# A change to a kernel

A Trainium2 kernel in raw Bass. Each change is traced through the code before it is run; then its result is given, and at the end why.

## The inputs

From the reference program:

~~~python
D_MODEL = 1024
BATCH = 1
SEQ = 512
DEPTH = 1
HEAD_DIM = 64
DIL_GROUPS = ((128, 1), (512, 4), (2048, 16))
DIL_HEADS_PER_GROUP = 4
N_DIL_HEADS = DIL_HEADS_PER_GROUP * len(DIL_GROUPS)
N_SB_HEADS = 8
DIL_WIDTH = N_DIL_HEADS * HEAD_DIM
DIL_OUT_WIDTH = DIL_HEADS_PER_GROUP * HEAD_DIM
SB_WIDTH = N_SB_HEADS * HEAD_DIM
D_FF = 4 * D_MODEL
BLOCK = 128
RMS_EPS = 1e-6
NEG_INF = -1e30
IN_COLS = 3 * DIL_WIDTH + 3 * SB_WIDTH + 2 * D_MODEL
SPLITS = (DIL_WIDTH, 2 * DIL_WIDTH, 3 * DIL_WIDTH,
          3 * DIL_WIDTH + SB_WIDTH, 3 * DIL_WIDTH + 2 * SB_WIDTH, 3 * DIL_WIDTH + 3 * SB_WIDTH,
          3 * DIL_WIDTH + 3 * SB_WIDTH + D_MODEL)
CHUNK = 64
N_META = 16
EPS = 1e-6
POOL_WIDTH = 512
POOL_GROUPS = 4
POOL_GROUP_DIM = POOL_WIDTH // POOL_GROUPS
POOL_WINDOWS = (2, 4, 8, 16)
GLA_HEADS = 4
GLA_DK = 64
GLA_DV = 128
GLA_KEY = GLA_HEADS * GLA_DK
GLA_VAL = GLA_HEADS * GLA_DV
GLA_GATE_RANK = 16
GLA_TAU = 16.0
D_FF_2 = 4 * D_MODEL
def setup_inputs(seed=0):
    out = dict(first_inputs(seed))
    for name, value in second_inputs(seed + 1).items():
        if name != "x":
            out[name + "_2"] = value
    return out
def setup_inputs(seed=0):
    import zlib
    import numpy as np
    out = dict(_drawn_inputs(seed))
    spreads = {}
    factors = {'norm_mix_g': 4.122,
     'b_gate': 8.0,
     'b_gate_2': 3.797,
     'gla_norm_2': 4.107,
     'norm_mlp_g': 4.287}
    for name, (base, spread) in spreads.items():
        noise = np.random.default_rng([zlib.crc32(name.encode()), seed]).standard_normal(out[name].shape)
        drawn = base * np.exp(spread * noise) if base else spread * noise
        out[name] = __import__('jax').numpy.asarray(drawn.astype(out[name].dtype))
    for name, factor in factors.items():
        out[name] = (out[name] * factor).astype(out[name].dtype)
    return out
~~~

## The kernel

This version passes the check below. Parts that the changes do not touch are left out, as marked.

~~~python
from contextlib import ExitStack
import concourse.bass as bass
from concourse import mybir
F32 = mybir.dt.float32
F32R = mybir.dt.float32r
I32 = mybir.dt.int32
BF16 = mybir.dt.bfloat16
U32 = mybir.dt.uint32
ALU = mybir.AluOpType
ACT = mybir.ActivationFunctionType
AX_X = mybir.AxisListType.X
P = 128
DM = 1024
# ... lines 14 to 17 left out
ONE, ALL, REAL = 1, 2, 3
HALF2 = S2 // 2
DH = 64
# ... lines 21 to 25 left out
HB = 256
# ... lines 27 to 31 left out
CH, NCH = 64, 9
PADL = NCH * CH
# ... lines 34 to 36 left out
LEVELS = (64, 32, 16, 8, 4, 2)
# ... lines 38 to 47 left out
T2_MLP = T2_OUT + 8
T_END = T2_MLP + 16 * CHUNKS
N_MIX, N_MERGE, N_MLP, N_HID = 0, 8, 16, 24
N2_MIX = N_HID + 8
N2_POOL, N2_PM, N2_O, N2_M, N2_FFN = N2_MIX + 8, N2_MIX + 12, N2_MIX + 16, N2_MIX + 20, N2_MIX + 28
N2_HID = N2_FFN + 8
def staged(n):
    return n + 1 - sum(KT for n0 in (N_MIX, N_MLP, N2_MIX, N2_FFN) if n0 < n)
def make_loads():
    loads, t = [], 0
    def add(name, at, kt, slabs):
        nonlocal t
        loads.append((name, at, kt, slabs, t))
        t += slabs
    def wide(name, base, tiles, kt=KT):
        n = 2 * KT // kt
        for i in range(0, tiles, n):
            add(name, base + i * P, kt, n)
    wide("w_in", 0, 18)
    wide("w_in", 3 * DIL_W + 3 * SB_W, 8)
    wide("w_in", 3 * DIL_W, 12)
    wide("w_in", 3 * DIL_W + 3 * SB_W + DM, 8)
    wide("w_up_dil", 0, 8, 2)
    wide("w_up_sb", 0, 8, 4)
    wide("w_out", 0, 8)
    assert t == T_MLP
    first_mlp = len(loads)
    for c in range(CHUNKS):
        wide("mlp_in", c * DM, 8)
        for i in range(4):
            add("mlp_out", (c, i), KT, 2)
    assert t == T2
    wide("w_in_2", 768, 2)
    add("w_in_2", 2048, KT, 1)
    wide("w_in_2", 512, 2)
    wide("w_in_2", 0, 4)
    wide("w_in_2", 1024, 4)
    wide("w_in_2", 1536, 4)
    add("pool_mix", 0, 4, 1)
    for i in range(0, 8, 2):
        add("w_in_2", 2064 + i * P, KT, 2)
        add("pool_out", i * P, 4, 2)
    wide("w_in_2", 2064 + DM, 8)
    wide("gla_out", 0, 8, 4)
    wide("w_out_2", 0, 8)
    assert t == T2_MLP
    second_mlp = len(loads)
    for c in range(CHUNKS):
        wide("mlp_in_2", c * DM, 8)
        for i in range(4):
            add("mlp_out_2", (c, i), KT, 2)
    return loads, first_mlp, second_mlp
def make_between():
    between = {t: [] for t in range(T2, T2_MLP)}
    between[T2_LR + 1] += [("gate_up",)]
    between[T2_LR + 2] += [("decay",)]
# ... lines 104 to 110 stand in the diff
            between[t] += [("unit_d", y)]
# ... lines 112 to 118 stand in the diff
    assert t <= T2_GY + 8
    between[T2_GY + 7] += [("kv", 0)]
    between[T2_GY + 8] += [("kv", 1)]
    for j in range(2):
        t = T2_GY + 11 + 4 * j
        between[t] += [("o_mm", j)]
        between[t + 1] += [("o_sq", j)]
        between[t + 2] += [("o_scale", j)]
        between[t + 3] += [("o_norm", 2 * j)]
        between[t + 5] += [("o_norm", 2 * j + 1)]
    return between
def build(nc, d):
    loads, first_mlp, second_mlp = make_loads()
    between = make_between()
    slab = {}
    for p, (_, _, kt, n, t) in enumerate(loads):
        for i in range(n):
            slab[t + i] = (p, i, kt, n)
    def weight_view(name, at, kt, cols):
        if name == "pool_mix":
            return d["w_pool_mix_2"][0].rearrange("g c e -> c g e")
        if name in ("mlp_out", "mlp_out_2"):
            c, i = at
            w = d["w_mlp_out" if name == "mlp_out" else "w_ff2_2"][0]
            return w[c * DM:(c + 1) * DM, i * 256:(i + 1) * 256].rearrange("(k p) n -> p k n", p=P)
        w = d[{"w_in": "w_in", "w_up_dil": "w_up_dil", "w_up_sb": "w_up_sb", "w_out": "w_out",
               "mlp_in": "w_mlp_in", "w_in_2": "w_in_2", "pool_out": "w_pool_out_2",
               "gla_out": "w_gla_out_2", "w_out_2": "w_out_2", "mlp_in_2": "w_ff1_2"}[name]][0]
        return w[:, at:at + cols].rearrange("(k p) n -> p k n", p=P)
    ctx = ExitStack()
    with ctx:
        def sb(name, shape, dt=F32):
            return ctx.enter_context(nc.sbuf_tensor(name, shape, dt))
        def sem(name):
            return ctx.enter_context(nc.semaphore(name))
        X = sb("X", [P, KT, S2])
        AA, BB = sb("AA", [P, 2, KT, S2], F32R), sb("BB", [P, 2, KT, S2], F32R)
        Ah, Al, Bh, Bl = AA[:, 0], AA[:, 1], BB[:, 0], BB[:, 1]
        raw = sb("raw", [P, 2, 2 * DM])
        wh, wl = sb("wh", [P, 2, DM], F32R), sb("wl", [P, 2, DM], F32R)
        F = sb("F", [P, 2, S2])
        SQ = sb("SQ", [P, 2, META + S2])
        SS, RS = sb("SS", [P, S2]), sb("RS", [P, S2])
        RS1 = SS[:, 0:S1]
        ident, ones = sb("ident", [P, P]), sb("ones", [P, P], F32R)
        epsb = sb("epsb", [P, 1])
        vecT = sb("vecT", [P, NVEC])
        halfb = sb("halfb", [P, 16])
        wgu = sb("wgu", [32, 256])
        stat = sb("stat", [P, 5, 16])
        ebe = sb("ebe", [P, 2, NCH])
        masks = sb("masks", [P, 6, CH])
        identb, futureb = sb("identb", [P, P], BF16), sb("futureb", [P, P], BF16)
        AR = 19456
        with nc.sbuf_tensor("arena", [P, AR], F32) as arena:
            pass
# ... lines 175 to 184 left out
        ps = ctx.enter_context(nc.psum_tensor("ps", [P, 8, 512], F32))
# ... lines 186 to 221 left out
        Kn = region(3328, 2, CH * 8)
# ... lines 223 to 225 left out
        st = region(4480, 2, 8 * P)
        On, osq = region(6528, 2, S1), region(3328, 8, P)
        sc = region(7552, 2, S1)
        Vn = region(8576, 5, 4 * P)
        Qs = region(11136, 2, S1)
# ... lines 231 to 295 left out
        d_ready, d_abs, d_exp, qk_ready, mm_done, sc_done = (
            sem("d_ready"), sem("d_abs"), sem("d_exp"), sem("qk_ready"), sem("mm_done"), sem("sc_done"))
        kn_psum, kn_copied, kv_psum, st_done = sem("kn_psum"), sem("kn_copied"), sem("kv_psum"), sem("st_done")
        o_step, o_sq, o_ms, o_sqrt, o_rstd, o_copied, o_turned = (
            sem("o_step"), sem("o_sq"), sem("o_ms"), sem("o_sqrt"), sem("o_rstd"), sem("o_copied"),
# ... lines 301 to 323 left out
        def parity_rows(r):
            return slice(CH - CH * r, 2 * CH - CH * r)
# ... lines 326 to 403 left out
        def class_order(k, dst, src):
            return (dst[:, k, 0:S1].rearrange("p (c i) -> p i c", c=4), src[:, k, 0:S1].rearrange("p (i c) -> p i c", c=4))
# ... lines 406 to 445 left out
        def level_ref(y):
            l, j = y // 2, y % 2
            c0 = 1 if l < len(LEVELS) else 0
            b = LEVELS[l] if l < len(LEVELS) else CH
            at = b // 2 - 1 if l < len(LEVELS) else CH - 1
            v = bS[:, j, c0 * CH:(c0 + 8) * CH].rearrange("p (a b) -> p a b", b=b)
            return v, v[:, :, at:at + 1].to_broadcast([P, S1 // b, b]), b
        U_DIAG, U_END, U_START = 2 * len(LEVELS), 2 * len(LEVELS) + 2, 2 * len(LEVELS) + 4
# ... lines 454 to 459 left out
        def _(sp):
# ... lines 461 to 482 left out
            def mlp_loads(which, w1, w2):
                t0, _, p0 = MLPS[which]
                with sp.Fori(0, CHUNKS - 1) as c:
                    for i in range(8):
                        sp.wait_ge(lo_ready, t0 + 16 * c + 2 * i - 2)
                        if i < 4:
                            src = w1[:, bass.ds(c * DM + i * 256, 256)]
                        else:
                            src = w2[bass.ds(c * DM, DM), (i - 4) * 256:(i - 3) * 256]
                        sp.dma_start(raw[:, (p0 + i) % 2, :].rearrange("p (k n) -> p k n", k=KT),
                                     src.rearrange("(k p) n -> p k n", p=P))\
# ... lines 494 to 537 left out
        def _(pool):
# ... lines 539 to 557 left out
            for c in range(4):
                rows = slice(32 * c, 32 * c + 32)
                pool.iota(DI0[rows, :], pattern=[[-1, 256]], base=P + c, channel_multiplier=4).then_inc(di_ready, 1)
                pool.wait_ge(di_ready, 2 * c + 1)
                pool.iota(DI4[rows, :], pattern=[[-1, 128]], base=96, channel_multiplier=1).then_inc(di_ready, 1)
# ... lines 563 to 599 left out
            def add_block(upper, left, accumulate, landed):
                for i in range(2):
                    src = mlp_block(upper, left)[i * HB:(i + 1) * HB, :].rearrange("(k p) n -> p k n", p=P)
                    if accumulate:
                        pool.dma_start(sum_half(i), src, accum_op=ALU.add).then_inc(landed, 16)
                    else:
                        pool.dma_start(sum_half(i), src).then_inc(landed, 16)
# ... lines 607 to 622 left out
            def s13_sums(which, c, q):
# ... lines 624 to 626 left out
                rows, cols = w[c * DM:(c + 1) * DM, :], slice(q * 256, (q + 1) * 256)
# ... lines 628 to 633 left out
                for o, s in ((0, S3), (1, S1_)):
                    at = slice(q * 256 + o * P, q * 256 + o * P + P)
                    pool.dma_start(blk(sums[:, s]), rows[0:S1, at].rearrange("(k p) n -> p k n", p=P))                        .then_inc(s13_base, 16)
                pool.wait_ge(s13_base, 32 * u + 32)
                for kappa, s in ((0, S3), (1, S1_)):
                    pool.dma_start(blk(sums[:, s]), rows[kappa * S1:(kappa + 1) * S1, right]
                                   .rearrange("(k p) n -> p k n", p=P), accum_op=ALU.add).then_inc(s13_sum[q % 2], 16)
            after(pool.memset(masks[:, :, :], 1.0))
            for i, b in enumerate((32, 16, 8, 4, 2, 1)):
                for h in range(2):
                    v = masks[64 * h:64 * h + 64, i, :].rearrange("p (a b) -> p a b", b=b)
                    after(pool.affine_select(out=v, in_=v, compare_op=ALU.is_ge, fill=0.0, base=0,
                                             pattern=[[-b, CH // b], [0, b]], channel_multiplier=1))
                    after(pool.affine_select(out=v, in_=v, compare_op=ALU.is_ge, fill=0.0, base=b - 1,
                                             pattern=[[b, CH // b], [0, b]], channel_multiplier=-1))
# ... lines 649 to 658 left out
            pool.memset(reset.rearrange("p (a b) -> p a b", b=CH)[:, :, 0:1], 0.0).then_inc(zeros2_ready, 1)
# ... lines 660 to 704 left out
        def _(act):
# ... lines 706 to 718 left out
            def split(n, dst, src):
                act.wait_ge(f_ready, staged(n))
                act.activation(dst, src, ACT.Copy).then_inc(hi_split, 1)
            def square(norm, m, kind):
# ... lines 723 to 725 left out
                src = X[:, m, S2 - width(kind):S2]
                act.activation(SQ[:, f % 2, 0:width(kind)], src, ACT.Square).then_inc(sq_ready, 1)
# ... lines 728 to 859 left out
            def block_high(hi, src, i):
                act.activation(two(hi, i), src, ACT.Copy).then_inc(tw_hi, 1)
            def mlp_tokens():
# ... lines 863 to 911 left out
                def square_out(src, col, n):
                    if n > 0:
                        act.wait_ge(y_sq, n)
                    act.activation(waste[:, 0:src.shape[1]], src, ACT.Square, scale=DM ** -0.5,
# ... lines 916 to 1062 left out
            act.preload_act_table(ACT.Sqrt)
            for m in range(KT):
                if m >= 1:
                    convert(T_OUT + m + 1)
                feed(1, N_MLP + m, m, G_MLP, ONE, Bh, lambda: act.wait_ge(evac_done, T_OUT + m + 1))
            convert(T_MLP + 1)
            stats(1)
            mlp(ONE)
            def decay_exp():
                act.preload_act_table_set(EXP_LN_SET)
                for j in range(2):
                    u, e = UU[:, j, :], E2
                    act.wait_ge(u_ready, 2)
                    if j == 1:
                        act.wait_ge(la_ready, 1)
                    act.activation(e, u, ACT.Abs).then_inc(u_abs, 1)
                    act.wait_ge(u_abs, j + 1)
                    act.activation(e, e, ACT.Exp, scale=-1.0).then_inc(u_exp, 1)
                    act.wait_ge(u_exp, j + 1)
                    act.activation(e, e, ACT.Ln, bias=1.0).then_inc(u_ln, 1)
                for j in range(2):
                    act.wait_ge(bs_ready, j + 1)
                    act.activation(ebe[:, j, :], bS[:, j, CH - 1:PADL:CH], ACT.Exp, scale=1.0 / TAU)\
                       .then_inc(ebe_ready, 1)
            def job(what):
                kind = what[0]
                if kind == "decay":
                    decay_exp()
                elif kind == "v_rows":
                    h = what[1]
                    act.wait_ge(vr_psum, h + 1)
                    act.activation(Vn[:, 0:4, h * P:(h + 1) * P],
                                   ps[:, 6 + h % 2, :].rearrange("p (m d) -> p m d", m=4), ACT.Copy)\
                       .then_inc(vr_copied, 1)
                    if h == 3:
                        act.wait_ge(vr_psum, 5)
                        act.activation(Vn[0:CH, 4, :], ps[0:CH, 6, :], ACT.Copy).then_inc(vr_copied, 1)
                elif kind == "unit_d":
                    y = what[1]
                    l, j = y // 2, y % 2
                    if l == U_DIAG // 2:
                        return
                    x = exp_no(y)
                    e = Ed[:, x % 2, :]
                    if y < U_START:
                        act.wait_ge(d_ready, x + 1)
                        act.activation(e, e, ACT.Abs).then_inc(d_abs, 1)
                        act.wait_ge(d_abs, x + 1)
                        act.activation(e, e, ACT.Exp, scale=-1.0 / TAU).then_inc(d_exp, 1)
                    else:
                        act.wait_ge(qk_ready, y - 2 + 1)
                        act.activation(e, bS[:, j, CH:], ACT.Exp, scale=1.0 / TAU).then_inc(d_exp, 1)
                elif kind == "unit_mm":
                    y = what[1]
                    if U_END <= y < U_START:
                        j = y - U_END
                        act.wait_ge(kn_psum, j + 1)
# ... lines 1120 to 1126 stand in the diff
                        hh, r, i = x // 4, x // 2 % 2, x % 2
                        act.activation(osq[:, x, :], ps[:, 4 + 2 * hh + r, i * P:(i + 1) * P], ACT.Square,
                                       accum_out=stat[:, 0, 8 * j + x:8 * j + x + 1]).then_inc(o_sq, 1)
                elif kind == "o_scale":
                    j = what[1]
                    act.wait_ge(o_ms, j + 1)
                    r = stat[:, 1, 8 * j:8 * j + 8]
                    act.activation(r, r, ACT.Sqrt).then_inc(o_sqrt, 1)
                elif kind == "o_norm":
                    h = what[1]
                    n = N2_O + h
                    split(n, Ah[:, h, 0:S1], F[:, n % 2, 0:S1])
                elif kind == "pool_split":
                    g = what[1]
                    n = N2_POOL + g
                    split(n, Ah[:, g, 0:S1], F[:, n % 2, 0:S1])
            def evac(t):
                if t == T2_PM:
                    for g in range(4):
                        n = N2_PM + g
                        split(n, Ah[:, 4 + g, 0:S1], F[:, n % 2, 0:S1])
                elif T2_R <= t < T2_PM:
                    i = t - T2_R
                    act.wait_ge(evac_done, t + 1)
                    if i >= 2:
                        act.wait_ge(silu_done, i - 1)
                    act.activation(G2[:, i % 2, :], sr[:, i, :], ACT.Tanh, scale=0.5).then_inc(silu_tanh, 1)
                elif T2_GY <= t < T2_GB and (t - T2_GY) % 4 < 2:
                    gate(t, G2[:, (t - T2_GY) % 2, :])
                elif T2_GB <= t < T2_GO:
                    gate(t, GB2[:, t - T2_GB, :])
                elif T2_GO <= t < T2_OUT:
                    n = N2_M + t - T2_GO
                    if t == T2_GO:
                        act.wait_ge(slab_done, T2_GO)
                    split(n, Bh[:, t - T2_GO, 0:S1], F[:, n % 2, 0:S1])
            for t in range(T2, T2_OUT):
                if t > T2:
                    convert(t + 1)
                if t == T2:
                    act.wait_ge(ms_ready, 2)
                    act.activation(RS[:, :], RS[:, :], ACT.Sqrt).then_inc(sqrt_ready, 1)
                    act.activation(RS1, RS1, ACT.Sqrt).then_inc(sqrt1_ready, 1)
                if t > T2:
                    evac(t - 1)
                if t == T2_GO:
                    act.preload_act_table(ACT.Sqrt)
                for what in between[t]:
                    job(what)
            evac(T2_OUT - 1)
            for m in range(KT):
                convert(T2_OUT + m + 1)
                feed(3, N2_FFN + m, m, G_FFN2, REAL, Ah, lambda: act.wait_ge(evac_done, T2_OUT + m + 1))
            convert(T2_MLP + 1)
            stats(3)
            mlp(REAL)
        @block.vector
        def _(dve):
# ... lines 1185 to 1195 left out
            def split(n, lo, src, hi):
                dve.wait_ge(hi_split, n + 1)
                dve.tensor_tensor(lo, src, hi, ALU.subtract).then_inc(act_ready, 1)
# ... lines 1199 to 1225 left out
            def scaled(t, dst, kind, rows=P):
                scale = RS[0:rows, META:S2] if kind == REAL else RS[0:rows, 0:width(kind)]
                dve.wait_ge(slab_done, t + 1)
                dve.tensor_tensor(tokens(dst, kind), dense_psum(t, kind)[0:rows], tokens(scale, kind), ALU.mult)\
# ... lines 1230 to 1424 left out
            def block_low(blocks, src, i, n):
                hi, lo = blocks
                dve.wait_ge(tw_hi, n)
                dve.tensor_tensor(two(lo, i), src, two(hi, i), ALU.subtract).then_inc(tw_lo, 1)
# ... lines 1429 to 1578 left out
            def qkv_a(t, src):
                i = t - T_QKV_A
                dst = qa[:, i, :] if i < 6 else ka[:, i - 6, :]
                if i < 6:
                    return by_block(dst), src.rearrange("p (n r c) -> p n r c", n=4, c=4)
                if i in (6, 7):
                    return dst, src
                return by_class(dst), src.rearrange("p (i c) -> p i c", c=4)
# ... lines 1587 to 1619 left out
            for t in range(T_QKV_A + 3, T_GATE_A + 1):
                if t - 1 < T_V_A:
                    dve.wait_ge(slab_done, t)
                    dst, src = qkv_a(t - 1, dense_psum(t - 1, ONE))
                    dve.tensor_tensor(dst, src, qkv_a(t - 1, RS[:, 0:S1])[1], ALU.mult).then_inc(evac_done, 1)
# ... lines 1625 to 1818 left out
                elif t < T2_OUT:
                    m = t - T2_GO
                    n = N2_M + m
                    f, g = F[:, n % 2, 0:S1], G2[:, m % 2, :]
                    gated(t, 24 + m, GB2[:, m, :], g, REAL)
                    dve.wait_ge(evac_done, t + 1)
                    if m >= 2:
                        dve.wait_ge(act_ready, n - 1)
                    dve.tensor_tensor(f, ma[:, m, :], g, ALU.add).then_inc(f_ready, 1)
            def job(what):
                kind = what[0]
                if kind == "gate_up":
                    for j in range(2):
                        dve.wait_ge(gu_psum, j + 1)
                        dve.tensor_scalar(tokens(UU[:, j, :], 2), ps[:, 4 + 2 * j:6 + 2 * j, 0:HALF2],
                                          vecT[:, B_GATE2 + j:B_GATE2 + j + 1], None, ALU.add).then_inc(u_ready, 1)
                elif kind == "decay":
                    for j in range(2):
                        dve.wait_ge(u_ln, j + 1)
                        dve.scalar_tensor_tensor(out=la[:, j, PAD:PADL], in0=UU[:, j, :], scalar=0.0, in1=E2,
                                                 op0=ALU.min, op1=ALU.subtract).then_inc(la_ready, 1)
                        dve.wait_ge(la_ready, j + 1)
                        dve.tensor_tensor_scan(bS[:, j, :], reset, la[:, j, :], 0.0, ALU.mult, ALU.add)\
                           .then_inc(bs_ready, 1)
                    dve.wait_ge(bs_ready, 2)
                elif kind == "unit_d":
                    y = what[1]
                    if y // 2 == U_DIAG // 2 or y >= U_START:
                        return
                    x = exp_no(y)
                    v, ref, b = level_ref(y)
                    if x >= 2:
                        dve.wait_ge(qk_ready, (y - 2 if y < U_DIAG else y - 4) + 1)
                    dve.tensor_tensor(Ed[:, x % 2, :].rearrange("p (a b) -> p a b", b=b), v, ref, ALU.subtract)\
                       .then_inc(d_ready, 1)
                elif kind == "unit_qk":
                    y = what[1]
                    l, j = y // 2, y % 2
                    if l == U_DIAG // 2:
                        dve.sem_inc(qk_ready, 1)
                        return
                    x = exp_no(y)
                    e = Ed[:, x % 2, :]
                    dve.wait_ge(d_exp, x + 1)
                    if y < U_DIAG:
                        if y >= 2:
                            dve.wait_ge(mm_done, y - 1)
                        dve.tensor_tensor(Qp[:, j, :], q2[:, j, :], e, ALU.mult)
                        dve.tensor_tensor(Kp[:, j, :], k2[:, j, CH:], e, ALU.mult).then_inc(qk_ready, 1)
                    elif y < U_START:
                        dve.wait_ge(mm_done, U_DIAG - 2 + j + 1)
                        dve.tensor_tensor(Kp[:, j, :], k2[:, j, 0:8 * CH], e, ALU.mult).then_inc(qk_ready, 1)
                    else:
                        dve.tensor_tensor(Qs[:, j, :], q2[:, j, :], e, ALU.mult).then_inc(qk_ready, 1)
                    dve.wait_ge(qk_ready, y + 1)
                elif kind == "unit_mm":
                    y = what[1]
                    l, j = y // 2, y % 2
# ... lines 1877 to 1883 stand in the diff
                    else:
                        dve.wait_ge(sc_done, y - 1)
                        dve.copy_predicated(
                            dst.rearrange("p h (a b) -> p h a b", b=CH),
                            masks[:, l - 1, :].bitcast(U32).unsqueeze(1).unsqueeze(1).to_broadcast([P, 2, 4, CH]),
                            src.rearrange("p h (a b) -> p h a b", b=CH)).then_inc(sc_done, 1)
                elif kind == "kv":
                    j = what[1]
                    dve.wait_ge(kv_psum, j + 1)
                    dve.wait_ge(ebe_ready, 2)
                    if j == 0:
                        dve.wait_ge(kn_psum, 2)
                    for c in range(8):
                        kv = ps[:, 4 + 2 * j + c % 2, c // 2 * P:(c // 2 + 1) * P]
                        dst = st[:, j, c * P:(c + 1) * P]
                        if c == 0:
                            ins = dve.tensor_copy(dst, kv)
                        else:
                            ins = dve.scalar_tensor_tensor(out=dst, in0=st[:, j, (c - 1) * P:c * P],
                                                           scalar=ebe[:, j, c:c + 1], in1=kv,
                                                           op0=ALU.mult, op1=ALU.add)
                        ins.then_inc(st_done, 1)
                        dve.wait_ge(st_done, 8 * j + c + 1)
                elif kind == "o_scale":
                    j = what[1]
                    r = stat[:, 1, 8 * j:8 * j + 8]
                    dve.wait_ge(o_sq, 8 * j + 8)
                    dve.tensor_scalar(r, stat[:, 0, 8 * j:8 * j + 8], 4.0 / P, 4.0 * EPS, ALU.mult, ALU.add)\
                       .then_inc(o_ms, 1)
                    dve.wait_ge(o_sqrt, j + 1)
                    dve.reciprocal(r, r).then_inc(o_rstd, 1)
                    dve.wait_ge(o_rstd, j + 1)
                    if j == 1:
                        dve.wait_ge(o_turned, 2)
                    for hh in range(2):
                        dve.tensor_tensor(On[:, hh, :].rearrange("p (r i d) -> p r i d", r=2, i=2),
                                          ps[:, 4 + 2 * hh:6 + 2 * hh, 0:2 * P].rearrange("p r (i d) -> p r i d", i=2),
                                          r[:, 4 * hh:4 * hh + 4].rearrange("p (r i) -> p r i", r=2).unsqueeze(3)
                                          .to_broadcast([P, 2, 2, P]), ALU.mult).then_inc(o_copied, 1)
                elif kind == "o_norm":
                    h = what[1]
                    dve.wait_ge(o_turned, h + 1)
                    n = N2_O + h
                    f = F[:, n % 2, 0:S1]
                    for q in range(2):
                        half = slice(q * 4 * CH, (q + 1) * 4 * CH)
                        ins = dve.scalar_tensor_tensor(
                            out=f[:, half].rearrange("p (e t) -> p e t", e=4),
                            in0=ps[:, 1 + 2 * (h % 2), :].rearrange("p (e q t) -> p q e t", e=4, q=2)[:, q],
                            scalar=vecT[:, GLA_G + h:GLA_G + h + 1],
                            in1=sr[:, h, half].rearrange("p (e t) -> p e t", e=4), op0=ALU.mult, op1=ALU.mult)
                    ins.then_inc(f_ready, 1)
                    split(n, Al[:, h, 0:S1], f, Ah[:, h, 0:S1])
                elif kind == "pool_split":
                    g = what[1]
                    w = WINDOWS[g]
                    n = N2_POOL + g
# ... lines 1941 to 1950 left out
            for t in range(T2, T2_OUT + 1):
# ... lines 1952 to 1966 left out
                if t < T2_OUT:
                    for what in between[t]:
# ... lines 1969 to 1980 left out
        def _(pe):
# ... lines 1982 to 2006 left out
            def value_unit(t, Oh, Ol):
# ... lines 2008 to 2010 left out
                for k in range(4):
                    for a in range(4):
                        of = slice(a * P, (a + 1) * P)
                        xh, xl = Oh[:, 4 * half + k, of], Ol[:, 4 * half + k, of]
                        for i, (x, w) in enumerate(((xh, h), (xh, l), (xl, h))):
                            mm = pe.matmul(ps[:, value_banks(t) + a // 2, a % 2 * 256:a % 2 * 256 + 256], x, w[:, k, :],
                                           start=(half == 0 and k == 0 and i == 0 and a % 2 == 0),
                                           stop=(half == 1 and k == 3 and i == 2), skip_group_check=True)
# ... lines 2019 to 2035 left out
            def strassen_chunk(which, c):
# ... lines 2037 to 2044 left out
                def block_product(a, b, bank, first, ready=None, ks=range(4)):
                    for k in ks:
                        if ready is not None:
                            ready(k)
                        for i, (w, x) in enumerate(((a[0], Hh), (a[0], Hl), (a[1], Hh))):
                            mm = pe.matmul(ps[:, bank, 0:HB], w[:, k, :], hidden_part(x, k, b),
                                           start=(first and k == 0 and i == 0), stop=(k == 3 and i == 2),
                                           skip_group_check=True)
# ... lines 2053 to 2097 left out
            def mlp_tokens():
# ... lines 2099 to 2102 left out
                def turn(bank, m0, token, first):
                    for m in range(4):
                        mm = pe.matmul(ps[:, bank, m * P:(m + 1) * P], X[:, m0 + m, META + token:META + token + P],
                                       ident[:, :], is_transpose=True, start=(first and m == 0), stop=False,
                                       skip_group_check=True)
                    return mm
                def token_product(w, b, banks, turned=None):
                    h, l = rows_of(w[0]), rows_of(w[1])
                    first = turned is None
                    for i, bank in enumerate(banks):
                        if turned is not None:
                            turn(bank, turned[0], turned[1] + i * P, False)
                        for k in range(4):
                            xh, xl = (hidden_part(x, k, b)[:, i * P:(i + 1) * P] for x in (Hh, Hl))
                            for n, (x, v) in enumerate(((xh, h), (xl, h), (xh, l))):
                                mm = pe.matmul(ps[:, bank, :], x, v[:, k, :], start=(first and k == 0 and n == 0),
                                               stop=(k == 3 and n == 2), skip_group_check=True)
# ... lines 2120 to 2253 left out
            def dil_scores(u):
# ... lines 2255 to 2257 left out
                for b in range(2):
                    rows = slice(DH * b, DH * b + DH)
                    pe.matmul(ps[:, 2 + b, 0:c1], qa[rows, jp, n * P:(n + 1) * P],
                              ka[rows, jp, (n + 1 - nb) * P:(n + 1) * P], start=True, stop=True)
                for g in (1, 2):
                    i, col = 2 * g + jp, c1 + (g - 1) * w
                    for c in range(4):
                        for b in range(2):
                            rows = slice(DH * b, DH * b + DH)
                            mm = pe.matmul(ps[32 * c:32 * c + 32, 2 + b, col:col + w],
                                           qa[rows, i, n * P + 32 * c:n * P + 32 * c + 32],
                                           ka[rows, i, c * P:c * P + w], start=True, stop=True)
# ... lines 2270 to 2289 left out
            def dil_pv(u):
# ... lines 2291 to 2297 left out
                for i in range(nb):
                    for b in range(2):
                        j = 2 * jp + b
                        pe.matmul(ps[DH * b:DH * b + DH, oa_bank(k), jp * P:(jp + 1) * P],
                                  Vna[:, n + 1 - nb + i, j * DH:(j + 1) * DH], PT[:, b, i * P:(i + 1) * P],
                                  start=(i == 0), stop=False, skip_group_check=True)
                if n < 2 and jp == 0:
                    pe.wait_ge(vs_landed, 64)
                for g in (1, 2):
                    for c in range(4):
                        for b in range(2):
                            j, at = 2 * jp + b, jp * P + 32 * c
                            if n < 2:
                                if g == 2:
                                    mm = pe.matmul(ps[DH * b:DH * b + DH, oa_bank(k), at:at + 32],
                                                   Vs[n][0:2 * w, c, j * DH:(j + 1) * DH],
                                                   PT[0:2 * w, b, c1 + 32 * c:c1 + 32 * c + 32],
                                                   start=False, stop=True, skip_group_check=True)
# ... lines 2316 to 2318 left out
                            mm = pe.matmul(ps[DH * b:DH * b + DH, oa_bank(k), at:at + 32],
                                           Vna[0:w, c, head * DH:(head + 1) * DH], PT[0:w, b, col:col + 32],
                                           start=False, stop=(g == 2), skip_group_check=True)
# ... lines 2322 to 2340 left out
            def sb_scores_mm(w):
# ... lines 2342 to 2346 left out
                for b in range(2):
                    rows = slice(DH * b, DH * b + DH)
                    pe.matmul(ps[:, 2 + b, 0:nk], qb[rows, hp, n * P:(n + 1) * P], kb[rows, hp, 0:nk],
# ... lines 2350 to 2365 left out
            def sb_pv_mm(w):
# ... lines 2367 to 2372 left out
                for i in range(n + 1):
                    for b in range(2):
                        h = 2 * hp + b
                        mm = pe.matmul(ps[DH * b:DH * b + DH, ob_bank(n), hp * P:(hp + 1) * P],
                                       Vnb[:, i, h * DH:(h + 1) * DH], PTb[:, b, i * P:(i + 1) * P],
                                       start=(i == 0), stop=(i == n), skip_group_check=True)
# ... lines 2379 to 2389 left out
                        pe.wait_ge(oa_ready, 4)
                    full_slab(T_UP_A + i - 16, Bh, Bl, 0, ONE)
                if 0 <= i - 2 < 16:
                    sb_turn(i - 2)
                if 0 <= i - 3 < 16:
                    sb_pv_mm(i - 3)
                if i < 16:
                    sb_scores_mm(i)
            for t in range(T_UP_A + SB_STEPS - 16, T_UP_B):
                full_slab(t, Bh, Bl, 0, ONE)
            pe.wait_ge(ob_ready, 4)
            for t in range(T_UP_B, T_OUT):
                full_slab(t, Bh, Bl, 2, ONE)
            for t in range(T_OUT, T_MLP):
                full_slab(t, Ah, Al, 0, ONE, split_ready(N_MERGE) if t == T_OUT else None)
            mlp(ONE)
            def first_stats():
                pe.wait_ge(meta_sums, 2)
                pe.wait_ge(first_lo, 1)
                pe.matmul(ps[:, 7, :], ones[:, :], first_sums_hi[:, 0], start=True, stop=False)
                pe.matmul(ps[:, 7, :], ones[:, :], first_sums_lo[:, 0], start=False, stop=True)
                pe.wait_ge(first_lo, 2)
                pe.matmul(ps[:, 6, :], ones[:, :], first_sums_hi[:, 1], start=True, stop=False)
                pe.matmul(ps[:, 6, :], ones[:, :], first_sums_lo[:, 1], start=False, stop=True)
                pe.matmul(ps[:, 5, 0:META], ones[:, :], meta_sums_hi, start=True, stop=False)
                pe.matmul(ps[:, 5, 0:META], ones[:, :], meta_sums_lo, start=False, stop=True).then_inc(stat_done, 1)
            pe.wait_ge(meta_split, 1)
            slab_with_stats(T2, (Bh, Bl), ALL, split_ready(N2_MIX), first_stats, 6)
            def job(what):
                kind = what[0]
                if kind == "gate_up":
                    pe.wait_ge(evac_done, T2_LR + 1)
                    pe.wait_ge(ms_ready, 2)
                    for j in range(2):
                        for half in range(2):
                            mm = pe.matmul(ps[:, 4 + 2 * j + half, 0:HALF2], wgu[:, j * P:(j + 1) * P],
                                           lr[0:32, half * HALF2:(half + 1) * HALF2], start=True, stop=True)
                        mm.then_inc(gu_psum, 1)
                elif kind == "v_rows":
                    h = what[1]
                    pe.wait_ge(evac_done, T2_V + h + 1)
                    if h >= 2:
                        pe.wait_ge(vr_copied, h - 1)
                    else:
                        pe.wait_ge(u_ready, 2)
                    for m in range(4):
                        mm = pe.transpose(ps[:, 6 + h % 2, m * P:(m + 1) * P], v2[:, h, m * P:(m + 1) * P], ident[:, :])
                    mm.then_inc(vr_psum, 1)
                    if h == 3:
                        pe.wait_ge(vr_copied, 3)
                        for g in range(4):
                            mm = pe.transpose(ps[0:CH, 6, g * P:(g + 1) * P], v2[:, g, 4 * P:PADL], ident[:, :])
                        mm.then_inc(vr_psum, 1)
                elif kind == "unit_mm":
                    y = what[1]
                    l, j = y // 2, y % 2
# ... lines 2446 to 2453 stand in the diff
                        for c in range(8):
# ... lines 2455 to 2461 stand in the diff
                    else:
                        for m in range(4):
                            mm = pe.transpose(ps[:, 6 + j, m * P:(m + 1) * P], Kp[:, j, m * P:(m + 1) * P], ident[:, :])
                        mm.then_inc(kn_psum, 1)
                elif kind == "kv":
                    j = what[1]
                    pe.wait_ge(kn_copied, 2)
                    pe.wait_ge(vr_copied, 5)
                    for c in range(8):
                        i, rows = c // 2, slice(CH * (c % 2), CH * (c % 2) + CH)
                        for hh in range(2):
                            b = 64 * hh
                            mm = pe.matmul(ps[b:b + 64, 4 + 2 * j + c % 2, i * P:(i + 1) * P],
                                           Kn[rows, j, i * P + b:i * P + b + 64],
                                           Vn[rows, i, (2 * j + hh) * P:(2 * j + hh + 1) * P], start=True, stop=True)
                    mm.then_inc(kv_psum, 1)
                elif kind == "o_mm":
                    j = what[1]
                    if j == 0:
                        pe.wait_ge(st_done, 16)
# ... lines 2482 to 2509 stand in the diff
                        pe.wait_ge(f_ready, staged(N2_O + 1))
                    for hh in range(2):
                        pe.wait_ge(o_copied, 2 * j + hh + 1)
                        for r in range(2):
                            for i in range(2):
                                e = 2 * i + r
                                mm = pe.transpose(ps[:, 1 + 2 * hh, e * P:(e + 1) * P],
                                                  On[:, hh, (2 * r + i) * P:(2 * r + i + 1) * P], ident[:, :])
                        mm.then_inc(o_turned, 1)
            for t in range(T2, T2_OUT):
                if t == T2_PM:
                    slab_start(t)
                    pe.wait_ge(vr_copied, 5)
                    h, l = w_slab(wh, t % 2, 4), w_slab(wl, t % 2, 4)
                    for g in range(4):
                        pe.wait_ge(act_ready, N2_POOL + g + 1)
                        for i, (a, b) in enumerate(((h, Ah), (h, Al), (l, Ah))):
                            mm = pe.matmul(pool_bank(g), a[:, g, :], b[:, g, 0:S1], start=(i == 0), stop=(i == 2))
                    mm.then_inc(slab_done, 1)
                elif T2_GY <= t < T2_GB and (t - T2_GY) % 4 >= 2:
                    full_slab(t, Ah, Al, 4, REAL, split_ready(N2_PM))
                elif T2_GO <= t:
                    full_slab(t, Ah, Al, 0, REAL, split_ready(N2_O))
                elif t == T2_LR:
                    slab_start(t)
                    for k in range(KT):
                        for b in (Bh, Bl):
                            for half in range(2):
                                mm = pe.matmul(dense_psum(t, ALL)[:, half, :], w_slab(wh, t % 2, KT)[:, k, :],
                                               b[:, k, half * HALF2:(half + 1) * HALF2],
                                               start=k == 0 and b is Bh, stop=k == KT - 1 and b is Bl)
                    mm.then_inc(slab_done, 1)
                elif t < T2_Q or T2_A <= t < T2_R:
                    if t > T2:
                        full_slab(t, Bh, Bl, 0, ALL)
                else:
                    full_slab(t, Bh, Bl, 0, REAL, None, META)
                for what in between[t]:
                    job(what)
            for t in range(T2_OUT, T2_MLP):
                full_slab(t, Bh, Bl, 0, REAL, split_ready(N2_M) if t == T2_OUT else None)
            mlp(REAL)
_INS = ["x", "norm_mix_g", "w_in", "b_gate", "w_up_dil", "w_up_sb", "w_out", "norm_mlp_g", "w_mlp_in",
        "w_mlp_out", "norm_final_g", "meta_tokens_2", "norm_mix_2", "w_in_2", "w_pool_mix_2", "pool_scale_2",
        "w_pool_out_2", "w_gate_up_2", "b_gate_2", "gla_norm_2", "w_gla_out_2", "w_out_2", "norm_ffn_2",
        "w_ff1_2", "w_ff2_2", "norm_final_2"]
def kernel(**inputs):
    import numpy as _np
    import concourse.bacc as _bacc
    from concourse.bass_utils import run_bass_kernel_spmd as _run
    nc = _bacc.Bacc("TRN2", target_bir_lowering=False, num_devices=1)
    arrays, aps = {}, {}
    for name in _INS:
        a = _np.ascontiguousarray(inputs[name])
        arrays[f"in_{name}"] = a
        aps[name] = nc.dram_tensor(f"in_{name}", a.shape, mybir.dt.from_np(a.dtype), kind="ExternalInput").ap()
# ... lines 2566 to 2569 left out
~~~

## The check

Each version is built for the chip and then run in the instruction-level simulator with its race detector on. The run must end, and the outputs must be finite and agree with the reference within bounds. A version can fail by a data race, a semaphore race, a deadlock, NaN or inf, wrong values, a read of memory that it has not written, or a refusal by the build. The simulator fills memory that was never written with NaN and refuses most reads of bytes that still belong to an earlier tile.

## Change 1, to the kernel above

~~~diff
--- before.py
+++ after.py
@@ -104,7 +104,7 @@
     for g in range(4):
         between[T2_A + 2 * g + 2] += [("pool_split", g)]
         between[T2_V + g + 2] += [("v_rows", g)]
-    units = 2 * (len(LEVELS) + 3)
+    units, paired = 2 * (len(LEVELS) + 3), 2 * (len(LEVELS) + 1)
     t = T2_A
     for y in range(units + 2):
         if y < units:
@@ -112,7 +112,10 @@
         if 0 <= y - 1 < units:
             between[t] += [("unit_qk", y - 1)]
         if 0 <= y - 2 < units:
-            between[t] += [("unit_mm", y - 2)]
+            if y - 2 >= paired:
+                between[t] += [("unit_mm", y - 2)]
+            elif y % 2:
+                between[t] += [("unit_mm", y - 3), ("unit_mm", y - 2)]
         t += 1
         if t == T2_PM:
             t += 1
@@ -1120,7 +1123,7 @@
                         act.activation(Kn[:, j, :], ps[:, 6 + j, :], ACT.Copy).then_inc(kn_copied, 1)
                 elif kind == "o_sq":
                     j = what[1]
-                    act.wait_ge(o_step, 8 * j + 8)
+                    act.wait_ge(o_step, 4 * j + 4)
                     if j == 1:
                         act.wait_ge(o_sq, 8)
                     for x in range(8):
@@ -1877,7 +1880,7 @@
                     if y >= U_END:
                         return
                     dve.wait_ge(mm_done, y + 1)
-                    src = ps[:, 4:6, 0:4 * CH]
+                    src = ps[:, 4:6, j * 4 * CH:(j + 1) * 4 * CH]
                     dst = sc[:, j, :].rearrange("p (h x) -> p h x", h=2)
                     if l == 0:
                         dve.tensor_copy(dst, src).then_inc(sc_done, 1)
@@ -2446,8 +2449,8 @@
                     if y >= U_START:
                         return
                     pe.wait_ge(qk_ready, y + 1)
-                    if y >= 1:
-                        pe.wait_ge(sc_done, min(y, U_END))
+                    if y >= 2:
+                        pe.wait_ge(sc_done, min(y - 1, U_END) if y < U_END else U_END)
                     if y < U_END:
                         Q, K = (Qp, Kp) if l < U_DIAG // 2 else (q2, k2)
                         k0 = 0 if l < U_DIAG // 2 else CH
@@ -2455,7 +2458,7 @@
                             i, r = c // 2, c % 2
                             for hh in range(2):
                                 b = 64 * hh
-                                mm = pe.matmul(ps[parity_rows(r), 4 + hh, i * CH:(i + 1) * CH],
+                                mm = pe.matmul(ps[parity_rows(r), 4 + hh, (4 * j + i) * CH:(4 * j + i + 1) * CH],
                                                K[b:b + 64, j, k0 + c * CH:k0 + (c + 1) * CH],
                                                Q[b:b + 64, j, c * CH:(c + 1) * CH], start=True, stop=True)
                         mm.then_inc(mm_done, 1)
@@ -2482,28 +2485,25 @@
                         pe.wait_ge(qk_ready, U_START + 2)
                     else:
                         pe.wait_ge(o_copied, 2)
-                    for i in range(2):
-                        quads = [(4 * q + 2 * i + r, q, r) for r in range(2) for q in range(2)]
-                        for hh in range(2):
-                            h = 2 * j + hh
-                            if i == 1:
-                                pe.wait_ge(o_step, 8 * j + 3 + hh)
-                            for c, q, r in quads:
-                                rows = parity_rows(r)
-                                mm = pe.matmul(ps[CH * q:CH * q + CH, 4 + 2 * hh + r, i * P:(i + 1) * P],
-                                               sc[rows, j, hh * 4 * CH + c // 2 * CH:hh * 4 * CH + (c // 2 + 1) * CH],
-                                               Vn[rows, (c + 1) // 2, h * P:(h + 1) * P],
-                                               start=True, stop=False, skip_group_check=True)
-                            mm.then_inc(o_step, 1)
-                        for hh in range(2):
-                            b = 64 * hh
-                            pe.wait_ge(o_step, 8 * j + 4 * i + 1 + hh)
-                            for c, q, r in quads:
-                                mm = pe.matmul(ps[CH * q:CH * q + CH, 4 + 2 * hh + r, i * P:(i + 1) * P],
-                                               Qs[b:b + 64, j, c * CH:(c + 1) * CH],
-                                               st[b:b + 64, j, c * P:(c + 1) * P],
-                                               start=False, stop=True, skip_group_check=True)
-                            mm.then_inc(o_step, 1)
+                    chunks = [(4 * q + 2 * i + r, i, q, r) for i in range(2) for r in range(2) for q in range(2)]
+                    for hh in range(2):
+                        h = 2 * j + hh
+                        for c, i, q, r in chunks:
+                            rows = parity_rows(r)
+                            mm = pe.matmul(ps[CH * q:CH * q + CH, 4 + 2 * hh + r, i * P:(i + 1) * P],
+                                           sc[rows, j, hh * 4 * CH + c // 2 * CH:hh * 4 * CH + (c // 2 + 1) * CH],
+                                           Vn[rows, (c + 1) // 2, h * P:(h + 1) * P],
+                                           start=(i == 0), stop=False, skip_group_check=True)
+                        mm.then_inc(o_step, 1)
+                    for hh in range(2):
+                        b = 64 * hh
+                        pe.wait_ge(o_step, 4 * j + 1 + hh)
+                        for c, i, q, r in chunks:
+                            mm = pe.matmul(ps[CH * q:CH * q + CH, 4 + 2 * hh + r, i * P:(i + 1) * P],
+                                           Qs[b:b + 64, j, c * CH:(c + 1) * CH],
+                                           st[b:b + 64, j, c * P:(c + 1) * P],
+                                           start=False, stop=True, skip_group_check=True)
+                        mm.then_inc(o_step, 1)
                 elif kind == "o_scale":
                     j = what[1]
                     if j == 1:
~~~

### Trace

1. Hunks in order.
- `make_between`: `paired = 14`; `unit_mm` for units below 14 is scheduled in pairs, on odd `y`. Touches the job order of VectorE and TensorE.
- ScalarE `o_sq`: the `o_step` threshold becomes `4 * j + 4`.
- VectorE `unit_mm`: `src` takes columns `j * 256` onward of banks 4 and 5.
- TensorE `unit_mm`: new `sc_done` threshold.
- TensorE score matmuls: output columns move by `4 * j * CH`, banks 4 and 5.
- TensorE `o_mm`: all intra matmuls first, then all state matmuls; `start=(i == 0)`; banks 4 to 7; four `o_step` increments per `j`.

2. Constants and schedule. `U_DIAG = 12`, `U_END = 14`, `U_START = 16`, `units = 18`, `paired = 14 = U_END`. With `s` the loop's `y`, slot s=2 gets no `unit_mm`; s=3 gets units 0 and 1; s=9 gets 6 and 7; s=15 gets 12 and 13; s=16 to 19 get 14 to 17 singly. Each unit appears once, and `t` advances as before, so `assert t <= T2_GY + 8` sees the same value.

3. Shapes. `(4 * j + i + 1) * CH` reaches 512 at j=1, i=3, the bank's last fp32 column. `src` remains [128, 2, 256], matching `dst`. It is the only PSUM input of `tensor_copy` and `copy_predicated`. For each j, c = 0..7 and both `hh` cover both parities and all four column blocks, so every byte of `src` is written first. Each score matmul has `start=True, stop=True`; clearing written-bits leaves the other half's data in place.

4. TensorE waits in `unit_mm`. `sc_done` counts one per VectorE copy, units 0 to 13.
- Unit 0: `qk_ready >= 1` only. Writes columns 0:256.
- Unit 1: `qk_ready >= 2` only, since `if y >= 2` skips the `sc_done` wait. Writes columns 256:512.
- Unit 2: `sc_done >= 1`; unit 3: `>= 2`; unit 7: `>= 6`; unit 13: `>= 12`.
- Units 14 and 15: `>= 14`, as before for 14 and up.
Unit y overwrites the columns that copy y-2 read, and `sc_done >= y - 1` means that copy has ended. At the level of addresses the overwrite is ordered.

5. Does address order suffice in banks 4 and 5? The Trainium skill's page "PSUM — Partial Sum Buffer" states that a TensorE write and a VectorE read in one bank and quadrant at once collide even on disjoint columns, and that guards go by bank, not by address. VectorE's copy of unit 0 is guarded by `dve.wait_ge(mm_done, y + 1)`, so `mm_done >= 1`, and reads `ps[:, 4:6, 0:256]` on all 128 partitions. TensorE, after `mm.then_inc(mm_done, 1)` of unit 0, goes to unit 1 and writes `ps[parity_rows(r), 4 + hh, 256:512]`, which touches all four quadrants of both banks.

6. Search for an edge between copy 0 and the matmuls of unit 1.
- Copy before matmuls would need TensorE to wait on `sc_done >= 1` or something later. Unit 1 waits only on `qk_ready >= 2`, raised by `unit_qk` 1 in slot s=2, ahead of the copy in slot s=3. The removed `pe.wait_ge(sc_done, min(y, U_END))` was this edge.
- Matmuls before copy would need VectorE to have seen `mm_done >= 2`. In slot s=3 its order is `unit_d` 3, `unit_qk` 2, `unit_mm` 0, `unit_mm` 1. `unit_qk` 2 waits `mm_done >= y - 1 = 1`. `unit_d` 3 waits on `qk_ready >= 2`. Neither gives 2.
- Work before the jobs in the VectorE `t` loop is partly left out (lines 1952 to 1966); the printed evacuation waits on `slab_done`. TensorE runs `full_slab(t)` before `between[t]`, so a slab finished by that point in VectorE's stream precedes both units and says nothing of unit 1.
No edge exists in either direction: the two accesses share banks 4 and 5 unordered.

7. Later pairs. For even y, copy y waits `mm_done >= y + 1`, `unit_qk` y+2 waits the same value, and the matmuls of y+1 wait only `sc_done >= y`. At y=6: copy 6 needs `mm_done >= 7` and `sc_done >= 5`; unit 7's matmuls need `sc_done >= 6`, which is copy 5. The same hole recurs. In the last pair, `unit_qk` 14 waits `mm_done >= U_DIAG - 2 + j + 1 = 11`, so copy 12 against unit 13 is open too. For copy 1 against unit 2, the direct wait is only `sc_done >= 1`; unit 2 also waits `qk_ready >= 3`, raised before copy 1, so any cover must come through a slab wait in unprinted lines. The first pair does not depend on that.

8. Deadlock? In slot s=3, `unit_qk` 2 needs `mm_done >= 1`: TensorE reaches unit 0 after `full_slab(t)` of the same slot, with `qk_ready >= 1` from s=1. In s=4, `unit_qk` 3 needs `mm_done >= 2`, from s=3. In s=5, `unit_qk` 4 needs 3: unit 2 needs `qk_ready >= 3` and `sc_done >= 1`, both from s=3. In s=16, unit 14 needs `sc_done >= 14`, from s=15. The waits inside `full_slab` are left out. Among printed waits no cycle forms.

9. `Qp`/`Kp` reuse: `unit_qk` y overwrites half j after `mm_done >= y - 1`, the matmuls of unit y-2 that read it. Those lines stand untouched and still match the count.

10. `o_step` counts. Per j: two intra increments, two state increments. j=0 waits for 1 and 2; j=1 waits for 5 and 6. `o_sq` waits 4 and 8, the last increment of each j. All increments ride on matmuls, which complete in program order, so each value has one meaning.

11. Written-bits in `o_mm`. `chunks` lists i=0 first. For bank `4 + 2 * hh + r` and partitions `CH * q` onward, the i=0 matmul has `start=True`, clearing two quadrants and writing columns 0:128. The i=1 matmul finds columns 128:256 clear and overwrites. The other q uses other quadrants. State matmuls then find all bits set and add. The sums are right.

12. Row tiles in `o_mm`. Intra writes into one bank all use `parity_rows(r)`, one row tile. State writes into that bank use rows `64 * hh`, possibly another tile, and sit behind `pe.wait_ge(o_step, 4 * j + 1 + hh)`, the end of that `hh`'s intra group. The removed `i == 1` wait guarded intra writes after state writes, an order that no longer occurs within a j; across j, `pe.wait_ge(o_copied, 2)` holds.

13. Weighing. Build, counts and values close in steps 2, 3 and 8 to 12. The fault of steps 5 to 7 is a missing order on every schedule, first met at copy 0 against unit 1's matmuls, well before `o_mm`. The bytes are disjoint, so only a bank-level detector sees it, and the check counts bank conflicts as races. The forecast is a data race in banks 4 and 5.

Verdict before the run: it fails with a data race (chance of passing: 8 in 100).

### Result

The version failed with a data race.

~~~text
PsumBankConflict: PSUM bank conflict (core 0): DVE READ(ps) and the earlier PE WRITE(ps) both use PSUM bank 4, partitions 0-31, and nothing orders them: the earlier instruction is PE instruction #4657 and engine DVE is only synchronized with PE instructions through #4642.
Prior Instruction I-8630 :  PE Matmult out=[dt.float32@ps_set+2496:[[4096, 64], [1, 64]]] in=[dt.float32@arena_set+6464:[[19456, 64], [1, 64]], dt.float32@arena_set+7488:[[19456, 64], [1, 64]]] start_tensor_calc=True stop_tensor_calc=True tile_size=(64, 64) tile_position=(0, 0) 
Current Instruction I-3502 : DVE TensorCopy wait:S[mm_done]>=1 out=[dt.float32@arena_set+7552:[[19456, 128], [1, 512]]] in=[dt.float32@ps_set+2048:[[4096, 128], [512, 2], [1, 256]]]  update:S[sc_done]++1
~~~

## Trying a fix

Steps 5 to 7 found it. `mm_done>=1` orders copy 0 only through PE #4642, unit 0's last matmul. PE #4657 is unit 1's c=7, hh=0 matmul; its offset 2496 is column 448 of bank 4. Each bank handover must cover both units of a pair.

~~~diff
--- before.py
+++ after.py
@@ -1880,5 +1880,5 @@
                     if y >= U_END:
                         return
-                    dve.wait_ge(mm_done, y + 1)
+                    dve.wait_ge(mm_done, 2 * l + 2)
                     src = ps[:, 4:6, j * 4 * CH:(j + 1) * 4 * CH]
                     dst = sc[:, j, :].rearrange("p (h x) -> p h x", h=2)
@@ -2451,5 +2451,5 @@
                     pe.wait_ge(qk_ready, y + 1)
                     if y >= 2:
-                        pe.wait_ge(sc_done, min(y - 1, U_END) if y < U_END else U_END)
+                        pe.wait_ge(sc_done, min(y - j, U_END))
                     if y < U_END:
                         Q, K = (Qp, Kp) if l < U_DIAG // 2 else (q2, k2)
~~~

Copies y and y+1 of a pair now start after both units' matmuls, and the next pair's matmuls start after both copies, so banks 4 and 5 change hands whole. `y - j` gives 2, 2, 4, 4 up to 14, 14. A copy waits for matmuls of its own slot, whose `qk_ready` comes from the slot before, so no printed cycle forms. The remaining risk is a later fault in the regrouped `o_mm`, whose counts and written-bits close on paper. Chance of passing: 86 in 100.

The patched version passed the check.

The pass bears out the cause: with banks 4 and 5 handed over a pair at a time, the patch cures the fault and keeps the pairing and the regrouped `o_mm`. It gives up the overlap of a pair's first copy with its second unit's matmuls, which the shared quadrants of one bank cannot allow. The `sc_done` hunk was not run alone, so its need is not proven, and the patched version was not run on a chip.

## Why change 1 failed

The rule comes from the Trainium skill's page "PSUM — Partial Sum Buffer": a TensorE write and a VectorE read in one bank and quadrant at the same time collide even on disjoint columns. Before the change, `pe.wait_ge(sc_done, min(y, U_END))` held each unit behind the copy before it. A chip would be harmed whenever the two overlap: that page reports an error status and wrong data for the reader.

The trace in hindsight. The trace's forecast was right. Steps 5 and 6 decided it, naming the reported pair.

Step 7 overreaches: "`unit_qk` y+2 waits the same value" fails at y = 10, where unit 12 runs `dve.sem_inc(qk_ready, 1)` with no `mm_done` wait; by the printed waits the hole remains there too. Step 9 states its wait too widely: units 14 and 15 overwrite `Kp` behind `mm_done >= U_DIAG - 2 + j + 1`, that is 11 and 12, which covers units 10 and 11. Its conclusion stands, because units 12 and 13 read `q2` and `k2`.

Step 6 rested partly on left-out VectorE lines; the message settles that doubt, since it places VectorE's synchronization before unit 1. Step 8 rested on unprinted `full_slab` waits; the patched version ends its run, with longer waits in the same places. Whether copy 1 races unit 2 in the failing version, left open in step 7, was not run. The patched version orders that pair of accesses and the later pairs by printed waits, and its pass supports steps 10 to 12 in the simulator.

To carry over. When two units are moved into different columns of one PSUM bank so that they can overlap, check the waits per bank and quadrant, not per column: of any two accesses by different engines to the same bank and quadrant, one must wait for the other. Here the copies wait for both units' matmuls, and the next matmuls wait for both copies.
